# Re-homing the staging tiles of the kernel's opening section: where activation quarters and their differences live until their operand sets are built

A Trainium2 kernel in Tile, reviewed for correctness before it was run.

## The reference

~~~python
import math
import jax, jax.numpy as jnp
from jax import lax
import numpy as np
D_MODEL = 1024
BATCH = 1
SEQ = 2048
DEPTH = 1
N_Q_HEADS = 16
N_KV_HEADS = 2
HEAD_DIM = 64
Q_GROUP = N_Q_HEADS // N_KV_HEADS
ATTN_WIDTH = N_Q_HEADS * HEAD_DIM
KV_WIDTH = N_KV_HEADS * HEAD_DIM
WINDOW = 128
BLOCK = 128
NEG_INF = -1e30
NUM_BUCKETS = 32
MAX_DISTANCE = 128
POOL_WINDOWS = (2, 4, 8, 16)
N_POOL_GROUPS = 4
POOL_WIDTH = D_MODEL
POOL_GROUP_WIDTH = POOL_WIDTH // N_POOL_GROUPS
DEEPNORM_ALPHA = (2 * DEPTH) ** 0.25
DEEPNORM_BETA = (8 * DEPTH) ** -0.25
LN_EPS = 1e-5
SPLITS = (ATTN_WIDTH, KV_WIDTH, KV_WIDTH, ATTN_WIDTH, POOL_WIDTH, POOL_WIDTH, D_MODEL, D_MODEL)
IN_WIDTH = sum(SPLITS)
kernel_name = "hybrid_swa_sink_pool_deepnorm_adaln"
def layer_norm(x, gain, bias):
    xf = x.astype(jnp.float32)
    mu = jnp.mean(xf, axis=-1, keepdims=True)
    var = jnp.mean(jnp.square(xf - mu), axis=-1, keepdims=True)
    y = (xf - mu) * lax.rsqrt(var + LN_EPS)
    return (y * gain.astype(jnp.float32) + bias.astype(jnp.float32)).astype(x.dtype)
def t5_causal_bucket(dist):
    max_exact = NUM_BUCKETS // 2
    is_small = dist < max_exact
    d = jnp.maximum(dist, 1).astype(jnp.float32)
    large = max_exact + (jnp.log(d / max_exact) / math.log(MAX_DISTANCE / max_exact)
                         * (NUM_BUCKETS - max_exact)).astype(jnp.int32)
    large = jnp.minimum(large, NUM_BUCKETS - 1)
    return jnp.where(is_small, dist, large)
def band_structure(n_blocks, rel_bias):
    q_loc = jnp.arange(BLOCK)[:, None]
    k_loc = jnp.arange(2 * BLOCK)[None, :]
    dist = q_loc + BLOCK - k_loc
    in_window = (dist >= 0) & (dist < WINDOW)
    key_exists = (jnp.arange(n_blocks)[:, None, None] > 0) | (k_loc[None] >= BLOCK)
    mask = in_window[None] & key_exists
    bucket = t5_causal_bucket(jnp.maximum(dist, 0))
    bias = rel_bias.astype(jnp.float32)[bucket]
    bias = jnp.transpose(bias, (2, 0, 1)).reshape(N_KV_HEADS, Q_GROUP, BLOCK, 2 * BLOCK)
    return mask, bias
def sliding_window_sink_attention(q, k, v, sinks, bias, mask):
    B, S, _ = q.shape
    nb = S // BLOCK
    qb = q.reshape(B, nb, BLOCK, N_KV_HEADS, Q_GROUP, HEAD_DIM)
    def band(t):
        t = t.reshape(B, S, N_KV_HEADS, HEAD_DIM)
        t = jnp.pad(t, ((0, 0), (BLOCK, 0), (0, 0), (0, 0)))
        t = t.reshape(B, nb + 1, BLOCK, N_KV_HEADS, HEAD_DIM)
        return jnp.concatenate([t[:, :-1], t[:, 1:]], axis=2)
    kb, vb = band(k), band(v)
    logits = jnp.einsum('bnqhgd,bnkhd->bnhgqk', qb, kb).astype(jnp.float32) * (HEAD_DIM ** -0.5) + bias
    logits = jnp.where(mask[None, :, None, None], logits, NEG_INF)
    sink = jnp.broadcast_to(sinks.astype(jnp.float32).reshape(N_KV_HEADS, Q_GROUP, 1, 1),
                            logits.shape[:-1] + (1,))
    probs = jax.nn.softmax(jnp.concatenate([logits, sink], axis=-1), axis=-1)[..., :-1]
    out = jnp.einsum('bnhgqk,bnkhd->bnqhgd', probs.astype(v.dtype), vb)
    return out.reshape(B, S, ATTN_WIDTH)
def multiscale_causal_pool(u):
    B, S, _ = u.shape
    ug = u.reshape(B, S, N_POOL_GROUPS, POOL_GROUP_WIDTH).astype(jnp.float32)
    cs = jnp.concatenate([jnp.zeros((B, 1, N_POOL_GROUPS, POOL_GROUP_WIDTH), jnp.float32),
                          jnp.cumsum(ug, axis=1)], axis=1)
    outs = []
    for gi, w in enumerate(POOL_WINDOWS):
        csg = cs[:, :, gi]
        lo = jnp.pad(csg, ((0, 0), (w - 1, 0), (0, 0)))[:, :S]
        count = jnp.minimum(jnp.arange(1, S + 1), w).astype(jnp.float32)[None, :, None]
        outs.append((csg[:, 1:] - lo) / count - ug[:, :, gi])
    return jnp.stack(outs, axis=2).astype(u.dtype)
def setup_inputs(seed: int = 0) -> dict:
    key = jax.random.key(seed)
    ks = jax.random.split(key, 16)
    f32 = jnp.float32
    n = lambda k, shape: jax.random.normal(k, shape, f32)
    return {
        "x": n(ks[0], (BATCH, SEQ, D_MODEL)),
        "c": n(ks[1], (BATCH, D_MODEL)),
        "rel_bias": 0.5 * n(ks[2], (NUM_BUCKETS, N_Q_HEADS)),
        "w_ada": 0.1 * D_MODEL ** -0.5 * n(ks[3], (DEPTH, D_MODEL, 3 * D_MODEL)),
        "b_ada": 0.01 * n(ks[4], (DEPTH, 3 * D_MODEL)),
        "w_in": D_MODEL ** -0.5 * n(ks[5], (DEPTH, D_MODEL, IN_WIDTH)),
        "sinks": n(ks[6], (DEPTH, N_Q_HEADS)),
        "w_pool_mix": POOL_GROUP_WIDTH ** -0.5 * n(ks[7], (DEPTH, N_POOL_GROUPS, POOL_GROUP_WIDTH, POOL_GROUP_WIDTH)),
        "pool_scale": 1.0 + 0.1 * n(ks[8], (DEPTH, POOL_WIDTH)),
        "w_attn_proj": DEEPNORM_BETA * ATTN_WIDTH ** -0.5 * n(ks[9], (DEPTH, ATTN_WIDTH, D_MODEL)),
        "w_pool_proj": DEEPNORM_BETA * POOL_WIDTH ** -0.5 * n(ks[10], (DEPTH, POOL_WIDTH, D_MODEL)),
        "w_out": DEEPNORM_BETA * D_MODEL ** -0.5 * n(ks[11], (DEPTH, D_MODEL, D_MODEL)),
        "ln_gain": 1.0 + 0.02 * n(ks[12], (DEPTH, D_MODEL)),
        "ln_bias": 0.02 * n(ks[13], (DEPTH, D_MODEL)),
    }
def reference(x, c, rel_bias, w_ada, b_ada, w_in, sinks, w_pool_mix, pool_scale,
              w_attn_proj, w_pool_proj, w_out, ln_gain, ln_bias):
    B, S, _ = x.shape
    mask, bias = band_structure(S // BLOCK, rel_bias)
    offsets = [int(o) for o in np.cumsum(SPLITS)[:-1]]
    for l in range(DEPTH):
        mod = jax.nn.silu(c) @ w_ada[l] + b_ada[l]
        shift, scale, gate = jnp.split(mod, 3, axis=-1)
        u = x * (1.0 + scale[:, None, :]) + shift[:, None, :]
        h = u @ w_in[l]
        q, k, v, a_gate, p_in, p_gate, m_a, m_p = jnp.split(h, offsets, axis=-1)
        a = sliding_window_sink_attention(q, k, v, sinks[l], bias, mask) * jax.nn.silu(a_gate)
        a = a @ w_attn_proj[l]
        p = jnp.einsum('bsgc,gcd->bsgd', multiscale_causal_pool(p_in), w_pool_mix[l]).reshape(B, S, POOL_WIDTH)
        p = (p * pool_scale[l]) * jax.nn.silu(p_gate)
        p = p @ w_pool_proj[l]
        y = jax.nn.sigmoid(m_a) * a + jax.nn.sigmoid(m_p) * p
        y = (y @ w_out[l]) * (1.0 + gate[:, None, :])
        x = layer_norm(DEEPNORM_ALPHA * x + y, ln_gain[l], ln_bias[l])
    return x
_drawn_inputs = setup_inputs
def setup_inputs(seed=0):
    import zlib
    import numpy as np
    out = dict(_drawn_inputs(seed))
    spreads = {}
    factors = {'c': 4.439,
     'rel_bias': 8.0,
     'w_ada': 4.447,
     'b_ada': 8.0,
     'sinks': 8.0,
     'pool_scale': 7.063,
     'w_attn_proj': 3.191,
     'ln_gain': 2.89,
     'ln_bias': 2.747}
    for name, (base, spread) in spreads.items():
        noise = np.random.default_rng([zlib.crc32(name.encode()), seed]).standard_normal(out[name].shape)
        drawn = base * np.exp(spread * noise) if base else spread * noise
        out[name] = __import__('jax').numpy.asarray(drawn.astype(out[name].dtype))
    for name, factor in factors.items():
        out[name] = (out[name] * factor).astype(out[name].dtype)
    return out
~~~

## The kernel before

This version deadlocked:

~~~text
DeadlockException: Deadlock detected!
Tile u2_538 (needed by I-540, InstTensorCopy from kernel.py::271) is waiting for a slot of tag 'p' of pool 'g0' (bufs=4); all of that tag's slots are held by x_242, x_243, x_248, x_249.
Tile spare_557 (needed by I-558, InstDMACopy from kernel.py::46) is waiting for a slot of tag 'spare' (without tag= or offset=, a tile's tag is its name) of pool 'g0' (bufs=2); all of that tag's slots are held by spare_212, spare_221.
Tile W_724 (needed by I-726, InstDMACopy from kernel.py::207) is waiting for a slot of tag 'W' (without tag= or offset=, a tile's tag is its name) of pool 'wp' (bufs=2); all of that tag's slots are held by W_214, W_223.
Tile A22_1115 (needed by I-1117, InstDMACopy from kernel.py::208) is waiting for a slot of tag 'A22' (without tag= or offset=, a tile's tag is its name) of pool 'wp' (bufs=2); all of that tag's slots are held by A22_215, A22_224.
If the tiles on a line above must be live at the same time, raise bufs= for their tag or give some of them another tag.
  line 1116, in kernel: with _tile.TileContext(nc) as tc:
~~~

Parts that the change does not touch are left out, as marked.

~~~python
import math
from contextlib import ExitStack
import numpy as np
import concourse.bass as bass
import concourse.tile as tile
from concourse import mybir
from concourse.masks import make_identity
from concourse._compat import with_exitstack
F32 = mybir.dt.float32
F32R = mybir.dt.float32r
AF = mybir.ActivationFunctionType
ALU = mybir.AluOpType
PSUM = bass.MemoryType.PSUM
DRAM = bass.MemoryType.DRAM
P = 128
D = 1024
S = 2048
KT = D // P
CH = 512
NCH = S // CH
NB = CH // P
HEADS = 16
HD = 64
WIN = 128
BUCKETS = 32
MAX_DIST = 128
BIG = 1.0e30
ALPHA = 2.0 ** 0.25
EPS = 1e-5
POOL_W = (2, 4, 8, 16)
ET = 384
TQ, TK, TV, TAG, TPG, TMA, TMP = 0, 8, 9, 10, 18, 26, 34
# ... lines 33 to 69 left out
):
    nc = tc.nc
    pe, act, dve, pool, sp = (Ordered(tc, e) for e in (nc.tensor, nc.scalar, nc.vector, nc.gpsimd, nc.sync))
    dp = ctx.enter_context(tc.tile_pool(name="dp", bufs=1, space=DRAM))
    cp = ctx.enter_context(tc.tile_pool(name="cp", bufs=1))
    ps = ctx.enter_context(tc.tile_pool(name="ps", bufs=1, space=PSUM))
    wp = ctx.enter_context(tc.tile_pool(name="wp", bufs=1))
    def set_tile(pl, n):
        return pl.tile([P, 4, 2, CH], F32R, tag=f"set_{n}", name=f"set_{n}")
    sets = {n: set_tile(cp, n) for n in ("B11", "T1", "T2", "B21")}
    ident = cp.tile([P, P], F32, name="ident")
    mod = cp.tile([P, 24], F32, name="mod")
    nsink = cp.tile([P, HEADS], F32, name="nsink")
    psc = cp.tile([P, KT], F32, name="psc")
    carry = cp.tile([P, KT, 16], F32, name="carry")
    fix = cp.tile([P, 4, 16], F32, name="fix")
    mhalf = cp.tile([P, 1], F32, name="mhalf")
    warm = cp.tile([P, 1], F32, name="warm")
    wmix_d = dp.tile([KT, P, 2, KT, P], F32, name="wmix_d")
    e_d = dp.tile([HEADS, ET], F32, name="e_d")
    e_rep = dp.tile([P, HEADS, ET], F32, name="e_rep")
    gate_d = dp.tile([KT, P], F32, name="gate_d")
    set_names = ("B11", "T1", "T2", "B21", "T3", "B22", "T4", "B12")
    def set_store(name):
        return {n: dp.tile([2, P, 2, CH], F32, name=f"{name}_{n}") for n in set_names}
    def split_store(name):
        return {n: dp.tile([4, P, 2, CH], F32, name=f"{name}_{n}_split") for n in set_names}
    b12_d = dp.tile([2, P, 2, CH], F32, name="b12_d")
# ... lines 98 to 102 left out
    gates_d = {n: dp.tile([2, KT, 2, P, CH], F32, name=f"{n}_d") for n in ("ag", "pg", "ma", "mp")}
    y_d = dp.tile([S // P, P, KT, P], F32, name="y_d")
# ... lines 105 to 114 left out
    def bank(tag="mm"):
        return ps.tile([P, CH], F32, tag=tag, bufs={"mm": 4, "lg": 2, "pt": 1, "pv": 1}[tag], name=tag)
    class Pools:
        def __init__(self, name, **bufs):
            self.name, self.bufs = name, bufs
        def __enter__(self):
            self.stack = ExitStack()
            self.t = self.stack.enter_context(tc.tile_pool(name=self.name, bufs=1, reuse_waits="tile"))
# ... lines 123 to 125 left out
        def weights(self):
            return wp.tile([P, 3, CH], F32, tag="W", bufs=2, name="W")
        def last(self, own):
            return (self.t if own else wp).tile([P, CH], F32, tag="A22", bufs=2, name="A22")
        def split(self):
            return wp.tile([P, D], F32R, tag="wset", bufs=4, name="w_set")
        def spare(self, dt=F32):
            return self.t.tile([P, D], dt, tag="spare", bufs=self.bufs["spare"], name="spare")
        def c(self, name="c", dt=F32, tag="c"):
            return self.t.tile([P, CH], dt, tag=tag, bufs=self.bufs[tag], name=name)
# ... lines 136 to 165 left out
    def sums_to(ph, store, i, load, work, b12):
# ... lines 167 to 182 left out
        for at, name, z in (
            (4, "B11", (0, 0)), (4.7, "B12", (0, 1)), (5.4, "B21", (1, 0)), (6.1, "B22", (1, 1)),
            (8.5, "T1", (0, 1)), (10, "T2", (1, 1)), (11.5, "T4", (1, 0)), (13, "T3", (0, 0)),
        ):
            if b12 or name != "B12":
# ... lines 188 to 200 left out
    class Quad:
        def __init__(self, srcs, consume):
            self.srcs, self.consume = srcs, consume
        def load(self, ph, own, q=nc.sync, e=nc.gpsimd):
            self.w, self.a22 = ph.weights(), ph.last(own)
            x = self.w
            q.dma_start(x[:, 2, :], self.srcs[1][:, 0:CH])
# ... lines 208 to 242 left out
    def product(acc, w, name, first=False, i0=0, i1=4):
        t = sets[name]
        hi, lo = w
        for i in range(i0, i1):
            cols = slice(i * P, (i + 1) * P)
            mm3(
# ... lines 249 to 254 left out
                i == 3,
                skip_group_check=True,
            )
    def front(ph, q, tick):
        w = pair_split(ph, q.first())
        q.mid()
        a, b = bank(), bank()
        product(a, w[0], "B11", True)
        tick()
        product(b, w[1], "T1", True)
        tick()
        return a, b, None, None
    def back(ph, grp, opened, nxt, own, tick):
        st = []
        for q, (a, b, c, w) in zip(grp, opened):
# ... lines 270 to 275 left out
            if c is None:
                c = bank("lg")
                product(c, w[1], "T2", True)
            tick()
            nc.vector.tensor_tensor(u2, c, u2, ALU.add)
# ... lines 281 to 285 left out
        for x, (q, b, c, u2, p5) in enumerate(st):
            w = pair_split(ph, q.third())
            if x < len(nxt):
                nxt[x].load(ph, own)
            product(c, w[1], "T3", True)
            tick()
            nc.vector.tensor_tensor(p5, c, p5, ALU.add)
            q.consume(ph, 1, 1, p5)
            product(b, w[0], "B22")
            tick()
            c12 = ph.c("c12")
# ... lines 297 to 300 left out
        for q, b, c, u2, p5 in st:
            w = half_split(ph, q.a22)
            product(c, w, "T4")
            tick()
            nc.vector.tensor_tensor(u2, c, u2, ALU.add)
# ... lines 306 to 314 left out
    def ring(ph, groups, opened, hooks, nxt, after):
# ... lines 316 to 324 left out
        for gi, grp in enumerate(groups):
# ... lines 326 to 328 left out
            if gi + 1 < len(groups):
                opened = [front(ph, q, tick) for q in groups[gi + 1]]
        result = after(tick) if after else None
        if not (after and nxt):
            run_due(True)
        return result
    def steps(hooks, groups, start, todo):
# ... lines 336 to 342 left out
    PLAN = (
        (0, "B11", 0), (1, "B11", 1), (2, "T1", 0), (4, "T1", 1), (5, "T2", 0), (6, "T2", 1), (8, "B21", 0),
        (9, "B21", 1), (11, "T3", 0), (12, "T3", 1), (14, "B22", 0), (15, "B22", 1), (17, "T4", 0), (18, "T4", 1),
    )
    def set_half(ph, name, half, store):
        if store[name].shape[0] == 4:
            fill_set(name, half, store[name])
        else:
            build(ph, name, half, store[name])
    def planned(hooks, ph, store, last):
        for p, name, half in PLAN:
            if (p < 14) != last:
                continue
            key = (-1, p) if last else (0, p - 14)
            hooks.setdefault(key, []).append(lambda name=name, half=half: set_half(ph, name, half, store))
        return hooks
    def kv_quad(s):
        vts = []
        def consume(ph, mi, t, src):
            if mi == 0:
                take_k(s, t, src)
            else:
                vt = ph.c("vt")
                nc.scalar.copy(vt, src)
# ... lines 367 to 382 left out
    def wide(ph, i):
        return ph.t.tile([P, D], F32, tag=f"wide{i}", bufs=1, name=f"wide{i}")
# ... lines 385 to 410 left out
    def norm_row(ph, row, z):
        def small(name):
            return ph.t.tile([P, 1], F32, tag=name, bufs=2, name=name)
# ... lines 414 to 458 left out
    def bias_rows(ph):
        rel = ph.t.tile([HEADS, BUCKETS], F32, tag="c", bufs=ph.bufs["c"], name="rel")
        nc.sync.dma_start(rel, relT)
        et = ph.t.tile([HEADS, ET], F32, tag="c", bufs=ph.bufs["c"], name="et")
# ... lines 463 to 486 left out
    def moving_u():
        return (sets["B11"], sets["B21"]), (sets["T2"], sets["B22"])
    def first_q(ph, tick):
        raw, hi, lo = ph.spare(), ph.split(), ph.split()
# ... lines 491 to 499 left out
    def attention(ph, s, q0, nxt):
# ... lines 501 to 503 left out
        def ld(name, src):
            x = tp.tile([P, CH], F32, tag="ld", bufs=3, name=name)
# ... lines 506 to 517 left out
        def take_q(acc):
            qs = tp.tile([P, 2, CH], F32R, tag="qs", bufs=3, name="qs")
# ... lines 520 to 528 left out
        def bias_tile(j):
            bt = tp.tile([P, 2, 2 * P], F32, tag="bt", bufs=2, name="bt")
# ... lines 531 to 533 left out
        def pool_sums(m, t, acc):
            g = m // 2
            w = POOL_W[g]
            vb = tp.tile([P, 16 + CH], F32, tag="vb", bufs=1, name="vb")
# ... lines 538 to 541 left out
            while k < w:
                nx = tp.tile([P, 16 + CH], F32, tag="nxt", bufs=3, name="nxt")
# ... lines 544 to 557 left out
        def finish(kind, store, m, t, src, gate):
# ... lines 559 to 568 left out
            if (half, t) == (1, 0):
                later(store, "B21", i, x)
                return
            later(store, "B22", i, x)
            b11, t1, b21 = kept[kind, 0, 0], kept[kind, 0, 1], kept[kind, 1, 0]
            pool.tensor_tensor(t1, x, t1, ALU.subtract)
            later(store, "T2", i, t1)
            pool.tensor_tensor(b21, b21, t1, ALU.subtract)
            later(store, "T4", i, b21)
            pool.tensor_tensor(b11, t1, b11, ALU.subtract)
            later(store, "T3", i, b11)
        def score_mms(j, b, q, qs):
            k0 = P if s == 0 and b == 0 else 0
            lg = bank("lg").rearrange("p (h k) -> p h k", h=2)
            for h in range(2):
# ... lines 584 to 592 left out
        def turn_mms(L, k0):
            pt = ps.tile([P, 2, 2, P], F32, tag="pt", bufs=1, name="pt")
# ... lines 595 to 609 left out
        N = KT * 2 * NB
        U = 2 * NB
        def stage(kind, half, t):
            return tp.tile([P, CH], F32, tag=f"{kind}{half}{t}", bufs=1, name=f"{kind}{half}{t}")
# ... lines 614 to 616 left out
        tiles = {0: fetch(*slots[0][:2])}
        parts, accs, sums = {}, {}, {}
        lgs, exps, Ls, pvs, outs, ags, pgs = {}, {}, {}, {}, {}, {}, {}
        opened = []
# ... lines 621 to 634 left out
        def fill_one(n):
            x = (n - 60) // 2 if n < 64 else (n - 64) // 2
            if n < 64:
                if n % 2 == 0:
                    opened.append([bank(), bank(), None, None])
                k = (n - 60) % 3 == 0
                product(opened[x][k], pair(x, 0)[k], "T1" if k else "B11", True)
            elif n % 2 == 0 and x < 2:
                opened[x][2:] = [bank("lg"), pair(x, 1)]
                product(opened[x][2], pair(x, 1)[1], "T2", True)
        for n in range(N + 5):
            j, t, b = n // U, n // NB % 2, n % NB
# ... lines 647 to 655 left out
            if n - 3 in pvs:
                pv = pvs.pop(n - 3)
                jj, tt, bb = (n - 3) // U, (n - 3) // NB % 2, (n - 3) % NB
                if bb == 0:
                    outs[jj, tt] = tp.tile([P, CH], F32, tag="o", bufs=2, name="o")
                if bb == 1:
                    ags[jj, tt] = ld("ag", gates_d["ag"][s, jj, tt])
                o2 = tp.tile([HD, 2, P], F32, tag="o2", bufs=2, name="o2")
# ... lines 664 to 671 left out
            if pt is not None:
                h0 = k0 // P
                pth = tp.tile([P, 2, 2, P], F32R, tag="pth", bufs=2, name="pth")
                ptl = tp.tile([P, 2, 2, P], F32R, tag="ptl", bufs=2, name="ptl")
                act.copy(pth[:, h0:], pt[:, h0:])
            if n < N:
                lg, c0 = lgs.pop(n)
                L = tp.tile([P, 2, 260], F32, tag="L", bufs=3, name="L")
                nm = tp.tile([P, 2], F32, tag="nm", bufs=4, name="nm")
                sm = tp.tile([P, 2], F32, tag="sm", bufs=4, name="sm")
                act.copy(L[:, :, 256], nsink[:, 2 * j : 2 * j + 2])
                for h in range(2):
                    dve.tensor_tensor_reduce(
                        L[:, h, c0:256],
                        lg[:, h, c0:],
                        bts[j][:, h, c0:],
                        1.0,
                        nsink[:, 2 * j + h : 2 * j + h + 1],
                        ALU.add,
                        ALU.min,
                        nm[:, h : h + 1],
                    )
                    act.activation(
                        L[:, h, c0:257],
                        L[:, h, c0:257],
                        AF.Exp,
                        bias=nm[:, h : h + 1],
                        scale=-1.0,
                        accum_out=sm[:, h : h + 1],
                    )
                exps[n] = (L, c0, sm)
            if pt is not None:
                low(dve, ptl[:, h0:], pt[:, h0:], pth[:, h0:])
            if n - 1 in exps:
                E, e0, sm = exps.pop(n - 1)
                dve.tensor_scalar(E[:, 1, e0:256], E[:, 1, e0:256], sm[:, 1:2], None, ALU.mult)
                Ls[n - 1] = (E, e0)
            i = n // 2
            if i < len(slots):
                kind, m, st = slots[i]
                if n % 2 == 0:
                    accs[kind, m, st], parts[i] = projection(us[st])
                parts[i](tiles[i // 2][1:], 4 * (n % 2), 4 * (n % 2) + 4)
            elif n >= 60:
                fill_one(n)
            if pt is not None:
                pvs[n - 2] = value_mms((n - 2) // U, (n - 2) % U, k0, pth, ptl)
            w = n // 4 + 1
            if n % 4 == 0 and 2 * w < len(slots):
                tiles[w] = fetch(*slots[2 * w][:2])
            if w in tiles and tiles[w][0] is not None:
                raw, hi, lo = tiles[w]
                if n % 4 == 1:
                    act.copy(by_two(hi), raw)
                if n % 4 == 2:
                    low(pool, by_two(lo), raw, by_two(hi))
            if n % U == 2 and j + 1 < KT:
                bts[j + 1] = bias_tile(j + 1)
            for st in range(2):
                if n % U == 6 + 2 * st - (U if st else 0) and (m := j + 1 - st) < KT and ("q", m, st) in accs:
                    qs[m, st] = take_q(accs.pop(("q", m, st)))
            for what in puts:
                put(*what)
            puts.clear()
            for at, x, which in ((57, 0, 0), (60, 1, 0), (62, 0, 1), (64, 1, 1)):
                if n == at:
                    early_hi(x, which)
                if n == at + 1:
                    early_lo(x, which)
            if n in (59, 62):
                nxt_group[n // 62].mid()
            for st in range(2):
                if n % U == 3 + 2 * st and (j, st) in sums:
                    pgs[j, st] = ld("pg", gates_d["pg"][s, j, st])
                if n % U == ((4, 6 + (j + 1 < KT))[st]) and (j, st) in sums:
                    pl = pool_diff(j, sums.pop((j, st)), accs.pop(("mix", j, st)))
                    finish("p", pin_d[s], j, st, pl, pgs.pop((j, st)))
            for st in range(2):
                if n % U == 2 + 2 * st and ("mix", j, st) in accs:
                    sums[j, st] = pool_sums(j, st, accs["mix", j, st])
            for x in [x for x in outs if n == x[0] * U + x[1] * NB + NB + 2]:
                finish("a", ain_d[s], *x, outs.pop(x), ags.pop(x))
            if n in (26, 42):
                fill_set("T1", n // 42, nxt_store["T1"], sp)
            for start, name in ((57, "B11"), (58, "B21"), (59, "T2"), (61, "B22")):
                if n == start:
                    for half in range(2):
                        fill_set(name, half, nxt_store[name], sp)
            if n == 51:
                for q in nxt_group:
                    q.load(ph, False)
        for what in puts:
            put(*what)
        return opened
    make_identity(nc, ident)
    nc.vector.memset(mhalf, -0.5)
    nc.vector.memset(carry, 0.0)
    for g, w in enumerate(POOL_W):
        nc.vector.memset(fix[:, g, :], 1.0)
        for i in range(w - 1):
            nc.vector.memset(fix[:, g, i : i + 1], w / (i + 1.0))
    nc.scalar.activation(warm, mhalf, AF.Sigmoid)
    def fold_parts(ph, g):
        m, r, w = [], [], []
        def fetch(half):
            if half == 0:
                r.append(ph.c("mr"))
                sp.dma_start(r[0], mix[g])
            r.append(ph.spare())
            sp.dma_start(r[-1], wpt[g, half])
        def split(half):
            if half == 0:
                for n in ("mhi", "mlo"):
                    m.append(ph.t.tile([P, CH], F32R, tag="A22", bufs=2, name=n))
                act.copy(m[0], r[0])
                low(dve, m[1], r[0], m[0])
            w[:] = ph.split(), ph.split()
            act.copy(w[0], r[-1])
            low(dve, w[1], r[-1], w[0])
        def fold(half):
            mhi, mlo = m
            hi, lo = w
            for i in range(0, 4, 2):
                acc = bank("pt" if i else "pv").rearrange("p (e c) -> p e c", e=2)
                for e in range(2):
                    for ct in range(2):
                        a0 = ct * CH + (i + e) * P
                        cols = slice(ct * 256, (ct + 1) * 256)
                        mm3(acc[:, e], hi[:, a0 : a0 + P], lo[:, a0 : a0 + P], mhi[:, cols], mlo[:, cols], ct == 0, ct == 1)
                src = acc.rearrange("p e (m d) -> p e m d", m=2)
                st = [ph.c(n, F32R).rearrange("p (m e d) -> p m e d", m=2, e=2) for n in ("st_hi", "st_lo")]
                by = [x.rearrange("p m e d -> p e m d") for x in st]
                nc.scalar.copy(by[0], src)
                low(nc.vector, by[1], src, by[0])
                k = 4 * half + i
                for hl in range(2):
                    dst = wmix_d[2 * g : 2 * g + 2, :, hl, k : k + 2, :].rearrange("m p k d -> p m k d")
                    nc.gpsimd.dma_start(dst, as32(st[hl]))
        return (
            (0, lambda: fetch(0)),
            (1, lambda: split(0)),
            (2, lambda: (fold(0), fetch(1))),
            (3, lambda: split(1)),
            (4, lambda: fold(1)),
        )
    def modulate(u, k):
        dve.tensor_scalar(u, u, mod[:, 8 + k : 9 + k], mod[:, k : k + 1], ALU.mult, ALU.add)
    def gate_quads(s):
        kv, turn = kv_quad(s)
        quads = [kv]
        for name, base, kind in (("ag", TAG, "silu"), ("pg", TPG, "scaled"), ("ma", TMA, ""), ("mp", TMP, "")):
            for m in range(0, KT, 2):
                quads.append(gate_quad(s, name, base, m, kind))
        groups = [quads[i : i + 2] for i in range(0, 14, 2)] + [quads[14:15], quads[15:17]]
        return groups, turn
    def cols(t, n):
        return t[:, n * CH : (n + 1) * CH]
    def gate_modulation(ph, m, cb):
        wa = []
        def fetch():
            wa.append(ph.spare())
            sp.dma_start(wa[0], wada[m])
        def work():
            dve.tensor_tensor_reduce(
                wa[0], wa[0], cb, 1.0, mod[:, m : m + 1], ALU.mult, ALU.add, mod[:, m : m + 1]
            )
        return (0, fetch), (3, work)
    def head(ph):
        ct = ph.t.tile([P, KT], F32, tag="ct", bufs=1, name="ct")
        sg = ph.t.tile([P, KT], F32, tag="sg", bufs=1, name="sg")
        cb = ph.t.tile([P, D], F32, tag="cb", bufs=1, name="cb")
        big = kvp.tile([P, 4 * (P + 2 * CH)], F32, tag="kk", name="head_kk")
        small = kvp.tile([P, 2 * (2 * NB + 1) * P], F32, tag="vv", name="head_vv")
        early = [pl.tile([P, 4 * D], F32, tag=f"set_{n}", name=f"head_{n}") for n, pl in (("B22", cp), ("T3", ph.t), ("T4", ph.t))]
        places = [t[:, i * D : (i + 1) * D] for t in (*early, big) for i in range(4)]
        ws = [places[2 * k : 2 * k + 2] for k in range(KT)]
        late = [small[:, i * D : (i + 1) * D] for i in range(2)]
        by_pe = KT + 6
        sp.dma_start(ct, ccol)
        sp.dma_start(cb, c.partition_broadcast(P))
        act.dma_start(mod, bada)
        act.dma_start(psc, pscale)
        act.dma_start(nsink, sinks.partition_broadcast(P))
        act.activation(sg, ct, AF.Sigmoid)
        dve.tensor_tensor(ct, ct, sg, ALU.mult)
        dve.tensor_scalar(mod[:, KT:], mod[:, KT:], 1.0, None, ALU.add)
        dve.tensor_scalar(nsink, nsink, -1.0, None, ALU.mult)
        act.activation(late[0], cb, AF.Sigmoid)
        dve.tensor_tensor(cb, cb, late[0], ALU.mult)
        xs, ts, sums, starts = {}, {}, {}, []
        def load(k):
            for w, m in zip(ws[k], (k, KT + k)):
                sp.dma_start(w, (wadat if m < by_pe else wada)[m])
            if k in (0, 1, 6, 7):
                t = ph.spare() if k < 2 else late[k - 6]
                xs[k] = cols(t, 0), cols(t, 1)
                sp.dma_start(t, xt[0, k])
                return
            xs[k] = [ph.c("x") if k < 4 else ph.p("x") for h in range(2)]
            for h, x in enumerate(xs[k]):
                sp.dma_start(x, cols(xt[0, k], h))
        def pe_modulation(k):
            sums[k] = bank(("pv", "pt", "lg", "lg")[k % 4])
            for n, m in enumerate((k, KT + k)):
                if m < by_pe:
                    for i in range(KT):
                        mm(
                            sums[k][:, n : n + 1],
                            ws[k][n][:, i * P : (i + 1) * P],
                            ct[:, i : i + 1],
                            start=i == 0,
                            stop=i == KT - 1,
                        )
        def modulation(k):
            m = KT + k
            if m < by_pe:
                both = mod.rearrange("p (a k) -> p a k", a=3)[:, 0:2, k]
                dve.tensor_tensor(both, both, sums[k][:, 0:2], ALU.add)
            else:
                w = ws[k][1]
                dve.tensor_tensor_reduce(w, w, cb, 1.0, mod[:, m : m + 1], ALU.mult, ALU.add, mod[:, m : m + 1])
                dve.tensor_tensor(mod[:, k : k + 1], mod[:, k : k + 1], sums[k][:, 0:1], ALU.add)
            for x in xs[k]:
                act.activation(x, x, AF.Identity, bias=mod[:, k : k + 1], scale=mod[:, m : m + 1])
        def minus(dst, a, b):
            dve.tensor_tensor(dst, a, b, ALU.subtract)
        def parts(name, i, src):
            split_set(name, i, src, eng=(act, dve))
        def upper(i):
            pe_modulation(i)
            modulation(i)
            b11, b12 = xs[i]
            t = ts[i] = stages[i]()
            parts("B11", i, b11)
            minus(t, b12, b11)
            pool.dma_start(b12_d[i // 2, :, i % 2, :], b12)
            parts("T1", i, t)
        stages = (lambda: ph.last(True), lambda: ph.last(True), lambda: ph.c("t"), lambda: big[:, 4 * D :])
        def lower(i):
            pe_modulation(4 + i)
            modulation(4 + i)
            b21, b22 = xs[4 + i]
            parts("B21", i, b21)
            minus(ts[i], b22, ts[i])
            parts("T2", i, ts[i])
        def rest_sums(i):
            minus(xs[i][0], ts[i], xs[i][0])
            minus(xs[4 + i][0], xs[4 + i][0], ts[i])
        groups, turn = gate_quads(0)
        grp = groups[0]
        opened = [[bank(), bank(), None, None] for q in grp]
        def products(i):
            for w, (a, b, _, _) in zip(starts, opened):
                product(a, w[0], "B11", True, i, i + 1)
                product(b, w[1], "T1", True, i, i + 1)
        for k in range(KT):
            load(k)
            if k < 2:
                grp[k].load(ph, False, sp, None)
        upper(0)
        upper(1)
        for q in grp:
            q.sum1(dve)
            starts.append(pair_split(ph, q.first(), act, dve))
        upper(2)
        products(0)
        for q in grp:
            q.mid(pool, pool)
        upper(3)
        products(1)
        lower(0)
        products(2)
        lower(1)
        products(3)
        rest_sums(0)
        lower(2)
        rest_sums(1)
        for x, q in enumerate(grp):
            if x:
                lower(3)
            opened[x][3] = pair_split(ph, q.second(), act, dve)
            q.late(pool)
        rest_sums(3)
        rest_sums(2)
        late_sets(cp, "B22")
        late_sets(ph.t, "T3", "T4")
        rest = [
            lambda name=name, src=src: [parts(name, i, src(i)) for i in range(4)]
            for name, src in (("T3", lambda i: xs[i][0]), ("B22", lambda i: xs[4 + i][1]), ("T4", lambda i: xs[4 + i][0]))
        ]
        return groups, turn, opened, cb, rest
    def first_phase(ph, groups, turn, opened, cb, rest):
        hooks = {}
        def at(group, pos, f):
            hooks.setdefault((group, pos), []).append(f)
        for g in range(4):
            steps(hooks, groups, 28 * g, fold_parts(ph, g))
        for i in range(2):
            at(1, 1 + 2 * i, lambda i=i: turn(i))
        for j in range(KT):
            at(3 + j // 2, 3 + 5 * (j % 2), lambda j=j: spread_bias(j))
        for i in range(4):
            ks = (i, 4 + i)
            todo = sums_to(
                ph,
                u1_d,
                i,
                lambda x, r, ks=ks: sp.dma_start(x, xt[1, ks[r]]),
                lambda x, r, ks=ks: modulate(x, ks[r]),
                True,
            )
            steps(hooks, groups, 28 * i + 5, todo)
        for i in range(8):
            steps(hooks, groups, 28 * (i // 2) + 21 + i % 2, gate_modulation(ph, 2 * KT + i, cb))
        for n, f in zip((1, 2, 4), rest):
            at(0, n, f)
        at(0, 3, lambda: bias_rows(ph))
        for half in range(2):
            at(-1, 3 + half, lambda half=half: build(ph, "T2", half, b12_d))
        return ring(ph, groups, opened, hooks, [], lambda tick: first_q(ph, tick))
    def second_phase(ph, opened, groups, turn):
        hooks = {(1, 1 + 2 * i): [lambda i=i: turn(i)] for i in range(2)}
        for p, name, half in ((0, "T3", 0), (1, "T3", 1), (3, "T4", 0), (5, "T4", 1)):
            hooks.setdefault((0, p), []).append(lambda name=name, half=half: fill_set(name, half, u1_d[name]))
        cb = ph.t.tile([P, D], F32, tag="cb", bufs=1, name="cb")
        def gate_rows():
            nc.scalar.dma_start(gate_d.rearrange("k p -> p k"), mod[:, 16:24], allow_slow_non_contiguous=True)
            nc.scalar.dma_start(cb, gate_d.rearrange("k p -> (k p)").partition_broadcast(P))
        hooks[(0, 2)] = [gate_rows]
        def load_wo(x, k):
            for n in range(2):
                sp.dma_start(cols(x, n), wout[k, n])
        halves_of = [(name, half) for name in set_names[:-1] for half in range(2)]
        for i in range(4):
            ks = (i, 4 + i)
            todo = sums_to(
                ph,
                wo_d,
                i,
                lambda x, r, ks=ks: load_wo(x, ks[r]),
                lambda x, r: dve.tensor_tensor(x, x, cb, ALU.mult),
                False,
            )
            steps(hooks, groups, 5 + 26.5 * i, todo)
            for n in range(4):
                if halves_of:
                    steps(hooks, groups, 19 + 26.5 * i + 2.6 * n, resplit(ph, *halves_of.pop(0)))
        for half in range(2):
            hooks.setdefault((-1, 3 + half), []).append(lambda half=half: fill_set("T2", half, u1_d["B12"]))
        return ring(ph, groups, opened, hooks, [], lambda tick: first_q(ph, tick))
    def pairs(make):
        return [[make(m), make(m + 2)] for m in (0, 4)]
    kv_stack = ExitStack()
    kvp = kv_stack.enter_context(tc.tile_pool(name="kvp", bufs=1))
    def late_sets(pl, *names):
        for n in names:
            sets[n] = set_tile(pl, n)
    with Pools("g0", spare=2, p=4, c=5) as ph:
        started = head(ph)
        kk = kvp.tile([P, 2, 2, P + 2 * CH], F32R, tag="kk", name="kk")
        vv = kvp.tile([P, 2 * NB + 1, 2, P], F32R, tag="vv", name="vv")
        q0 = first_phase(ph, *started)
    with Pools("a0") as ph:
        gates1 = gate_quads(1)
        opened = attention(ph, 0, q0, (u1_d, gates1[0][0]))
    with Pools("g1", spare=2, p=4, c=5) as ph:
        late_sets(ph.t, "T4", "T3")
        q0 = second_phase(ph, opened, *gates1)
    with Pools("a1") as ph:
        attn0 = pairs(lambda m: attn_quad(0, m))
        opened = attention(ph, 1, q0, (ain0_d, attn0[0]))
    kv_stack.close()
    ta, vec = {}, {}
    with Pools("mix", spare=2, p=4, c=5) as ph:
        late_sets(ph.t, "T3", "T4")
        for k in range(4, KT):
            ta[k] = wide(ph, k)
        phases = []
        for s in range(2):
            phases.append((pairs(lambda m, s=s: attn_quad(s, m)) if s else attn0, ain_d[s]))
            phases.append((pairs(lambda m, s=s: pool_quad(s, m)), pin_d[s]))
        outs = [out_quad(k) for k in range(0, S // P, 2)]
        phases.append(([outs[i : i + 2] for i in range(0, 8, 2)], wo_d))
        for i, (groups, store) in enumerate(phases):
            hooks = {}
            if i == 0:
                for p, name, half in ((0, "T3", 0), (1, "T3", 1), (3, "T4", 0), (5, "T4", 1)):
                    hooks.setdefault((0, p), []).append(lambda name=name, half=half: fill_set(name, half, ain0_d[name]))
            else:
                planned(hooks, ph, store, False)
            after, nxt = None, []
            if i + 1 < len(phases):
                planned(hooks, ph, phases[i + 1][1], True)
                nxt = phases[i + 1][0][0]
                after = lambda tick, nxt=nxt: [front(ph, q, tick) for q in nxt]
            else:
                for name, src in (("gain", gain), ("lnb", lnb)):
                    vec[name] = wide(ph, len(vec))
                    nc.scalar.dma_start(vec[name], src.partition_broadcast(P))
                for row in range(6):
                    load_z(ph, row)
            if i in (2, 4):
                ta.clear()
            opened = ring(ph, groups, opened, hooks, nxt, after)
_INS = ['xt', 'xr', 'c', 'ccol', 'relT', 'wadat', 'wada', 'bada', 'win', 'wpt', 'sinks', 'mix', 'pscale', 'wap', 'wpp', 'wout', 'gain', 'lnb']
_OUT = (S, D)
def kernel(**inputs):
    import concourse.bacc as _bacc
    import concourse.tile as _tile
    from concourse.bass_utils import run_bass_kernel_spmd as _run
    a = {k: np.asarray(v) for k, v in inputs.items()}
    x = a["x"][0]
    wi = a["w_in"][0]
    def m_tiles(w, order=range(KT)):
        return w.reshape(KT, P, -1, P)[list(order)].transpose(2, 1, 0, 3).reshape(-1, P, D)
    by_halves = (0, 2, 4, 6, 1, 3, 5, 7)
    pin = 2 * D + 2 * P
    laid = {
        "xt": x.reshape(2, 2, CH, KT, P).transpose(0, 3, 4, 1, 2).reshape(2, KT, P, 2 * CH),
        "xr": x,
        "c": a["c"][0],
        "ccol": a["c"][0].reshape(KT, P).T,
        "relT": a["rel_bias"].T,
        "wadat": m_tiles(a["w_ada"][0][:, : 14 * P]),
        "wada": a["w_ada"][0].T.reshape(24, P, D),
        "bada": a["b_ada"][0].reshape(24, P).T,
        "win": np.concatenate([m_tiles(wi[:, :pin]), m_tiles(wi[:, pin + D :])]),
        "wpt": wi[:, pin : pin + D].T.reshape(4, 2, P, 2, CH).transpose(0, 3, 2, 1, 4).reshape(4, 2, P, D),
        "sinks": a["sinks"][0],
        "mix": a["w_pool_mix"][0].reshape(4, 2, P, 256).transpose(0, 2, 1, 3).reshape(4, P, 512),
        "pscale": a["pool_scale"][0].reshape(KT, P).T,
        "wap": m_tiles(a["w_attn_proj"][0], by_halves),
        "wpp": m_tiles(a["w_pool_proj"][0], by_halves),
        "wout": a["w_out"][0].reshape(KT, P, 2, CH).transpose(0, 2, 1, 3),
        "gain": a["ln_gain"][0],
        "lnb": a["ln_bias"][0],
    }
    nc = _bacc.Bacc("TRN2", target_bir_lowering=False, num_devices=1)
    arrays, args = {}, []
    for name in _INS:
        v = np.ascontiguousarray(laid[name])
        arrays[f"in_{name}_dram"] = v
        args.append(nc.dram_tensor(f"in_{name}_dram", v.shape, mybir.dt.from_np(v.dtype), kind="ExternalInput").ap())
    args.append(nc.dram_tensor("out_0_dram", _OUT, F32, kind="ExternalOutput").ap())
    with _tile.TileContext(nc) as tc:
        kernel_body(tc, *args)
    r = _run(nc, [arrays], core_ids=[0])
    return r.results[0]["out_0_dram"].reshape(1, S, D)
~~~

## The change

The opening section loads the eight row blocks of the transposed input, modulates them and builds the operand sets of a seven-product fast matrix multiply. The change frees tag `p` by the time the ring's `u2` and `p5` need it: the short-lived differences `ts[i]` now take the four `p` slots. The longer-lived quarters of blocks 4 and 5 move to the fifth `c` slot, the tail of `big`, and the two `A22` slots of the phase pool. The part of `T4` that reads the tail of `big` is built at once, so that `kk` can take over that memory.

~~~diff
--- before.py
+++ after.py
@@ -866,9 +866,12 @@
                 t = ph.spare() if k < 2 else late[k - 6]
                 xs[k] = cols(t, 0), cols(t, 1)
                 sp.dma_start(t, xt[0, k])
                 return
-            xs[k] = [ph.c("x") if k < 4 else ph.p("x") for h in range(2)]
+            if k < 4:
+                xs[k] = [ph.c("x") for h in range(2)]
+            else:
+                xs[k] = [big[:, 4 * D :] if k == 5 else ph.c("x"), ph.last(True)]
             for h, x in enumerate(xs[k]):
                 sp.dma_start(x, cols(xt[0, k], h))
         def pe_modulation(k):
             sums[k] = bank(("pv", "pt", "lg", "lg")[k % 4])
@@ -900,14 +903,13 @@
         def upper(i):
             pe_modulation(i)
             modulation(i)
             b11, b12 = xs[i]
-            t = ts[i] = stages[i]()
+            t = ts[i] = ph.p("t")
             parts("B11", i, b11)
             minus(t, b12, b11)
             pool.dma_start(b12_d[i // 2, :, i % 2, :], b12)
             parts("T1", i, t)
-        stages = (lambda: ph.last(True), lambda: ph.last(True), lambda: ph.c("t"), lambda: big[:, 4 * D :])
         def lower(i):
             pe_modulation(4 + i)
             modulation(4 + i)
             b21, b22 = xs[4 + i]
@@ -954,11 +956,16 @@
         rest_sums(3)
         rest_sums(2)
         late_sets(cp, "B22")
         late_sets(ph.t, "T3", "T4")
+        parts("T4", 1, xs[5][0])
         rest = [
-            lambda name=name, src=src: [parts(name, i, src(i)) for i in range(4)]
-            for name, src in (("T3", lambda i: xs[i][0]), ("B22", lambda i: xs[4 + i][1]), ("T4", lambda i: xs[4 + i][0]))
+            lambda name=name, src=src, ks=ks: [parts(name, i, src(i)) for i in ks]
+            for name, src, ks in (
+                ("T3", lambda i: xs[i][0], range(4)),
+                ("B22", lambda i: xs[4 + i][1], range(4)),
+                ("T4", lambda i: xs[4 + i][0], (0, 2, 3)),
+            )
         ]
         return groups, turn, opened, cb, rest
     def first_phase(ph, groups, turn, opened, cb, rest):
         hooks = {}
~~~

## The check

The check is the build for the chip, then a run in the instruction-level simulator with its race detector on. The run must end, and the outputs must be finite and agree with the reference within bounds. The ways it can end:

A. it passes
B. a data race: two accesses to the same memory (SBUF, PSUM or DRAM) that nothing orders, a PSUM bank conflict among them
C. a semaphore race: a wait that different increments can meet, or an increment or clear that is not ordered with a wait and can change what the wait sees
D. deadlock or hang: instructions wait on each other for ever, whether the build finds the cycle, the simulator stops, or the run times out
E. NaN or inf turns up in an output or on the way
F. wrong values: finite, but they differ from the reference by more than the check allows
G. a read of memory that was never written or still holds another tile's data, or an access out of bounds
H. the build refuses the kernel: no space, an operand or instruction that the hardware rules do not allow, or a check of the builder such as low-precision accumulation
I. the chip stops the program with an error

## The review, before the run

The change alters no arithmetic. The risk is slot lifetime against the fixed order of the `Ordered` engines.

**Tag `p` (4 slots).** `ts[i] = ph.p("t")` takes all four. The last readers are `parts("T2", ...)` and `rest_sums(i)`, both inside `head`. The ring's `u2` comes later and finds the slots free, so the reported `p` wait is cured.

**Tag `c` (5 slots).** Blocks 2 and 3 take four and `xs[4][0]` takes the fifth. `xs[2][1]` and `xs[3][1]` end with `minus` and the store to `b12_d`, so two slots are free for `mr` at the ring's start. Safe.

**`big` and `kk`.** `big` has 4·(128+1024) = 4608 columns, so `big[:, 4 * D :]` is 512 wide and disjoint from the weight places. `xs[5][0]` is last read by the new `parts("T4", 1, xs[5][0])`, after `rest_sums(1)` and before `kk` is written. The remaining `T4` parts are `(0, 2, 3)`, so each part is built once. `head_T4` holds `ws[4]` and `ws[5]`, whose readers all come earlier. Safe.

**`A22` of the phase pool (2 slots).** `ph.last(True)` now holds `xs[4][1]` and `xs[5][1]`. `lower` reads them, but their last reader is the `B22` entry of `rest`. That entry is queued by `for n, f in zip((1, 2, 4), rest): at(0, n, f)`, so it runs at hook (0, 2).

The same pool and tag serve `fold_parts`: `m.append(ph.t.tile([P, CH], F32R, tag="A22", bufs=2, name=n))`, written first by `act.copy(m[0], r[0])`. For g = 0, `steps(hooks, groups, 28 * g, fold_parts(ph, g))` starts at 0 and `split(0)` has offset 1, which gives hook (0, 1).

The body of `steps` is not shown. The old report supports unit ticks: `spare_557`, the second tile of `fetch(0)`, follows `u2`'s copy I-540 by about one twelve-matmul product plus a few ids. That places `fetch(0)` at tick 0.

So act's program order is `act.copy(mhi, mr)` at (0, 1), then the `B22` splits with `eng=(act, dve)` at (0, 2). `mhi` needs a slot held by `xs[4][1]` or `xs[5][1]`. Those are released only after act has run the `B22` splits, which `Ordered` puts behind the `mhi` copy. That is a cycle. Previously `ts[0]` and `ts[1]` held these slots and died inside `head`, so the cycle is new.

**Is `Ordered` strict?** Its body is hidden, but the old report fits a strict chain. `spare_557` was stuck on the spares of blocks 0 and 1, whose last readers are the `T3` splits at (0, 1). Free reordering would probably have let those splits run and released the spares.

**Tag `spare` (2 slots).** This is a second suspicion, untouched by the change. `fetch(0)` needs a spare at tick 0 while blocks 0 and 1 hold both. `split(0)` then issues `act.copy(w[0], r[-1])`, which reads that spare. It was queued in (0, 1) before `T3`, because the `steps` calls precede the `at` calls. `T3` must release the spare from behind that copy in act's order. This looks like another cycle, and it may have been part of the old failure.

**Checked and safe.** The next group's weight loads come after tick 3 on plain `nc.sync`. Tile orders the accesses to every moved buffer, so no race is added. PSUM tags and accumulation flags are untouched. `xs[5][0] - ts[1]` is still the right `T4` value. No new SBUF tags or larger slots appear.

The place that deserves the least trust is `xs[k] = [..., ph.last(True)]` against the `mhi`/`mlo` tiles of the first fold. A pass needs `Ordered` to be a mere preference, or the first fold to run after `B22`.

A 0.11, B 0.01, C 0.01, D 0.82, E 0.01, F 0.01, G 0.01, H 0.02, I 0.00.

Forecast: D

## The result

The version deadlocked.

~~~text
DeadlockException: Deadlock detected!
Tile spare_559 (needed by I-560, InstDMACopy from kernel.py::46) is waiting for a slot of tag 'spare' (without tag= or offset=, a tile's tag is its name) of pool 'g0' (bufs=2); all of that tag's slots are held by spare_212, spare_221.
Tile W_726 (needed by I-728, InstDMACopy from kernel.py::207) is waiting for a slot of tag 'W' (without tag= or offset=, a tile's tag is its name) of pool 'wp' (bufs=2); all of that tag's slots are held by W_214, W_223.
Tile A22_1115 (needed by I-1117, InstDMACopy from kernel.py::208) is waiting for a slot of tag 'A22' (without tag= or offset=, a tile's tag is its name) of pool 'wp' (bufs=2); all of that tag's slots are held by A22_215, A22_224.
Tile mhi_575 (needed by I-577, InstTensorCopy from kernel.py::46) is waiting for a slot of tag 'A22' of pool 'g0' (bufs=2); all of that tag's slots are held by A22_243, A22_248.
If the tiles on a line above must be live at the same time, raise bufs= for their tag or give some of them another tag.
  line 1123, in kernel: with _tile.TileContext(nc) as tc:
~~~

## The repair

A later version passed the same check. Against the failing version:

~~~diff
--- before.py
+++ after.py
@@ -776,19 +776,19 @@
         def fetch(half):
             if half == 0:
                 r.append(ph.c("mr"))
                 sp.dma_start(r[0], mix[g])
             r.append(ph.spare())
             sp.dma_start(r[-1], wpt[g, half])
         def split(half):
             if half == 0:
                 for n in ("mhi", "mlo"):
-                    m.append(ph.t.tile([P, CH], F32R, tag="A22", bufs=2, name=n))
+                    m.append(wp.tile([P, CH], F32R, tag="A22", bufs=2, name=n))
                 act.copy(m[0], r[0])
                 low(dve, m[1], r[0], m[0])
             w[:] = ph.split(), ph.split()
             act.copy(w[0], r[-1])
             low(dve, w[1], r[-1], w[0])
         def fold(half):
             mhi, mlo = m
             hi, lo = w
             for i in range(0, 4, 2):
@@ -966,36 +966,36 @@
                 ("T4", lambda i: xs[4 + i][0], (0, 2, 3)),
             )
         ]
         return groups, turn, opened, cb, rest
     def first_phase(ph, groups, turn, opened, cb, rest):
         hooks = {}
         def at(group, pos, f):
             hooks.setdefault((group, pos), []).append(f)
         for g in range(4):
-            steps(hooks, groups, 28 * g, fold_parts(ph, g))
+            steps(hooks, groups, (14, 42, 70, 94)[g], fold_parts(ph, g))
         for i in range(2):
             at(1, 1 + 2 * i, lambda i=i: turn(i))
         for j in range(KT):
             at(3 + j // 2, 3 + 5 * (j % 2), lambda j=j: spread_bias(j))
         for i in range(4):
             ks = (i, 4 + i)
             todo = sums_to(
                 ph,
                 u1_d,
                 i,
                 lambda x, r, ks=ks: sp.dma_start(x, xt[1, ks[r]]),
                 lambda x, r, ks=ks: modulate(x, ks[r]),
                 True,
             )
-            steps(hooks, groups, 28 * i + 5, todo)
+            steps(hooks, groups, (1, 29, 57, 80)[i], todo)
         for i in range(8):
-            steps(hooks, groups, 28 * (i // 2) + 21 + i % 2, gate_modulation(ph, 2 * KT + i, cb))
+            steps(hooks, groups, 28 * (i // 2) + 20 + i % 2, gate_modulation(ph, 2 * KT + i, cb))
         for n, f in zip((1, 2, 4), rest):
             at(0, n, f)
         at(0, 3, lambda: bias_rows(ph))
         for half in range(2):
             at(-1, 3 + half, lambda half=half: build(ph, "T2", half, b12_d))
         return ring(ph, groups, opened, hooks, [], lambda tick: first_q(ph, tick))
     def second_phase(ph, opened, groups, turn):
         hooks = {(1, 1 + 2 * i): [lambda i=i: turn(i)] for i in range(2)}
         for p, name, half in ((0, "T3", 0), (1, "T3", 1), (3, "T4", 0), (5, "T4", 1)):
~~~

## Which parts matter

Each of these was run through the same check:

- only the part of the repair at lines 785 to 785 (from `m.append(ph.t.tile([P, CH], F32R, tag="A22", bufs=2, name=n))`) of the failing version: deadlocked, as before
- only the part of the repair at lines 975 to 975 (from `steps(hooks, groups, 28 * g, fold_parts(ph, g))`) of the failing version: deadlocked ("DeadlockException: Deadlock detected! / Tile W_1076 (needed by I-1078, InstDMACopy from kernel.py::207) is waiting for a slot of tag 'W' (without tag= or offset=, a tile's tag is its name) of pool 'wp' (bufs=2); all of that tag's slots are held by W_670, W_728. / Tile A22_1788 (needed by I-1790, InstDMACopy from kernel.py::208) is waiting for a slot of tag 'A22' (without tag= or offset=, a tile's tag is its name) of pool 'wp' (bufs=2); all of that tag's slots are held by A22_1077, A22_1165.")
- only the part of the repair at lines 990 to 992 (from `steps(hooks, groups, 28 * i + 5, todo)`) of the failing version: deadlocked, as before
- the repair without its part at lines 785 to 785 (from `m.append(ph.t.tile([P, CH], F32R, tag="A22", bufs=2, name=n))`) of the failing version: deadlocked ("DeadlockException: Deadlock detected! / Tile W_1082 (needed by I-1084, InstDMACopy from kernel.py::207) is waiting for a slot of tag 'W' (without tag= or offset=, a tile's tag is its name) of pool 'wp' (bufs=2); all of that tag's slots are held by W_674, W_738. / Tile A22_1794 (needed by I-1796, InstDMACopy from kernel.py::208) is waiting for a slot of tag 'A22' (without tag= or offset=, a tile's tag is its name) of pool 'wp' (bufs=2); all of that tag's slots are held by A22_1083, A22_1165.")
- the repair without its part at lines 975 to 975 (from `steps(hooks, groups, 28 * g, fold_parts(ph, g))`) of the failing version: deadlocked, as before
- the repair without its part at lines 990 to 992 (from `steps(hooks, groups, 28 * i + 5, todo)`) of the failing version: deadlocked ("DeadlockException: Deadlock detected! / Tile A22_1403 (needed by I-1405, InstDMACopy from kernel.py::208) is waiting for a slot of tag 'A22' (without tag= or offset=, a tile's tag is its name) of pool 'g0' (bufs=2); all of that tag's slots are held by A22_671, A22_729. / Tile W_1076 (needed by I-1078, InstDMACopy from kernel.py::207) is waiting for a slot of tag 'W' (without tag= or offset=, a tile's tag is its name) of pool 'wp' (bufs=2); all of that tag's slots are held by W_670, W_728.")

## Why

**What the change set up.** In `load`, `xs[k] = [big[:, 4 * D :] if k == 5 else ph.c("x"), ph.last(True)]` puts the second halves of blocks 4 and 5 into the two `A22` slots of `g0`. The numbers agree. The old report had x_242, x_243 for block 4 and x_248, x_249 for block 5. In the new one, A22_243 is the second tile of `load(4)`, and A22_248 is the only tile of `load(5)`. The last readers of these halves are the `B22` splits of `rest`, hooked by `zip((1, 2, 4), rest)` at (0, 2). Before the change `ts[0]` and `ts[1]` held the slots and died inside `head`.

**The A22 cycle.** In code order:
1. The loads take both slots.
2. `split(0)` of the first fold issues `act.copy(m[0], r[0])` into `mhi`. The ids fit: `mhi` 575, `mlo` 576, copy I-577.
3. The `B22` splits follow, with `eng=(act, dve)`.

`mhi` waits for a slot that only step 3 releases, and act must pass step 2 first. This is the `mhi_575` line.

**The spare cycle.** spare_212 and spare_221 hold blocks 0 and 1. Their last readers are the `T3` splits at (0, 1). `fetch(0)`, traced earlier, needs a spare (spare_559). `split(0)` then reads it with `act.copy(w[0], r[-1])`, and it was registered before `T3`. So the load waits for `T3`, and `T3` sits behind the copy on act. This cycle is older than the change, since none of its steps was changed; the old report has the same spare line. The change did cure `p`: that line is gone.

`W_726` and `A22_1115` are loads of later groups, waiting on group 0's tiles. They read as consequences of the stall.

**What the repair does.** Line 975 moves the first fold from 0 to 14, behind all of `rest`. Alone, it makes the spare_559 and mhi_575 lines disappear, but a later deadlock shows. Without it, the other parts deadlock as before. It therefore removes the printed fault, and the cure is real because the order changes.

Line 785 is needed as well, and the likely reason is that move. W_670 is followed by A22_671 and W_728 by A22_729. The run that left out 990 to 992 reports 671 and 729 in `g0`, so group 1 keeps its `A22` there. Groups 0 and 2 use `wp`. `PLAN`'s `p - 14` suggests 14 positions a group, so the fold now falls in group 1, whose own tiles fill both `g0` slots. Moving `mhi` and `mlo` to `wp` avoids them. Alone, line 785 deadlocks as before: it does not move the fold, and A22_215 and A22_224 hold the `wp` slots at that time.

Lines 990 to 992 move the first `sums_to` from 5 to 1, and `gate_modulation` from 21 to 20. The last printed step of `sums_to` is at 13, so its printed steps ended at 18, inside the fold's 14 to 18; now they end at 14. Left out, the build deadlocks on A22_1403 and W_1076. All three parts are needed, and none suffices alone.

**Not settled.** The body of `Ordered` and most of `steps` and `ring` are left out above, so strict engine order and the hook positions are inferred. No run isolates the spare cycle from the A22 cycle. The exact cycles of the later deadlocks are not pinned, since `mhi` is not listed in them. Whether the `gate_modulation` shift from 21 to 20 matters by itself was not run.

## On a chip

The build stops at this deadlock while the schedule is made, so no program reaches a chip; this rests on the tool message. If the same order were written with hand-made waits, act would wait for ever on a slot that its own later instructions free, which is the unsatisfiable set of waits that the Trainium skill's "Debugging Trainium Hangs" gives as a usual cause of hangs.

## The review in hindsight

The review named the fault and the letter. The deciding step was to follow the two `A22` slots to their last reader and set that beside the other user of the same tag: "`mhi` needs a slot held by `xs[4][1]` or `xs[5][1]`. Those are released only after act has run the `B22` splits". The tool's line, with A22_243 and A22_248 as holders, says the same.

It also picked out the older spare cycle, by noticing that the `steps` calls come before the `at` calls. It inferred from the earlier report that `Ordered` is strict, and said that this was an inference. Its claims that `p` was cured and that `c` had room for `mr` agree with the new report, which lists neither.

One sentence must not be read for more than it says: "A pass needs `Ordered` to be a mere preference, or the first fold to run after `B22`." That states a necessary condition, and the review claimed no more: the run of line 975 alone moves the fold and still deadlocks. The review did not follow the fold's `A22` tiles against the quads' own `A22` tiles in later groups. That question belongs to the moved fold of the repair and does not touch the verdict on this version.

## What to carry to other kernels

When tiles are moved to another tag to cure a slot deadlock, list every other user of the new tag and place the last reader of the moved tile against the first write of the next user, in the order of the engine that does both. If every instruction that could free a slot of that tag comes later on the same in-order engine than the write that waits, it is a cycle. Treat every line of the old deadlock report as a possible cycle of its own: here the `p` line was cured and the spare line stayed. After moving work in time, check the pools again at its new place, since the shift alone only brought up a later deadlock.
